# A change to a kernel

A Trainium2 kernel in raw Bass for eight cores. Each change is traced through the code before it is run; then its result is given, and at the end why.

## The inputs

From the reference program:

~~~python
D_MODEL = 2048
BATCH = 32
SEQ = 256
DEPTH = 1
DEC_BATCH = 8
DEC_SEQ = 1024
GRID_W = 64
D_MIX = D_MODEL
D_CHUNK = D_MIX // 2
D_SSM = D_MIX - D_CHUNK
CHUNK = 128
CHUNK_HEADS = 8
CHUNK_HEAD_DIM = D_CHUNK // CHUNK_HEADS
SSM_GROUP = 16
N_SSM_GROUPS = D_SSM // SSM_GROUP
SSM_STATE = 64
D_IN = 2 * D_CHUNK + D_SSM
D_FF = 4 * D_MODEL
N_MOD = 6
EPS = 1e-6
DT_MIN = 1e-3
DT_MAX = 1e-1
def setup_inputs(seed: int = 0) -> dict:
    key = jax.random.key(seed)
    ks = jax.random.split(key, 32)
    f32 = jnp.float32
    nrm = lambda k, shape, s: jax.random.normal(k, shape, f32) * s
    gain = lambda k, shape: 1.0 + 0.02 * jax.random.normal(k, shape, f32)
    lam_im_base = math.pi * jnp.arange(SSM_STATE, dtype=f32)
    return {
        "x_prompt": nrm(ks[0], (BATCH, SEQ, D_MODEL), 1.0),
        "x_sample": nrm(ks[1], (DEC_BATCH, DEC_SEQ, D_MODEL), 1.0),
        "state_ssm": nrm(ks[2], (DEC_BATCH, DEPTH, 2, 2, N_SSM_GROUPS, SSM_STATE), 0.3),
        "c": nrm(ks[3], (DEC_BATCH, D_MODEL), 1.0),
        "c_ctx": nrm(ks[4], (D_MODEL,), 1.0),
        "w_ada": nrm(ks[5], (DEPTH, D_MODEL, N_MOD * D_MODEL), 0.5 * D_MODEL ** -0.5),
        "b_ada": nrm(ks[6], (DEPTH, N_MOD * D_MODEL), 0.02),
        "g_pre_mix": gain(ks[7], (DEPTH, D_MODEL)),
        "w_in": nrm(ks[8], (DEPTH, D_MODEL, D_IN), D_MODEL ** -0.5),
        "chunk_w_s": nrm(ks[9], (DEPTH, CHUNK_HEADS, CHUNK, CHUNK), CHUNK ** -0.5),
        "chunk_b_s": gain(ks[10], (DEPTH, CHUNK_HEADS, CHUNK)),
        "chunk_g_v": gain(ks[11], (DEPTH, D_CHUNK)),
        "ssm_lam_re": -0.5 + 0.01 * jax.random.normal(ks[12], (DEPTH, 2, N_SSM_GROUPS, SSM_STATE), f32),
        "ssm_lam_im": lam_im_base + 0.01 * jax.random.normal(ks[13], (DEPTH, 2, N_SSM_GROUPS, SSM_STATE), f32),
        "ssm_log_dt": jax.random.uniform(ks[14], (DEPTH, 2, N_SSM_GROUPS), f32, math.log(DT_MIN), math.log(DT_MAX)),
        "ssm_b_re": nrm(ks[15], (DEPTH, 2, N_SSM_GROUPS, SSM_STATE, SSM_GROUP), (2 * SSM_GROUP) ** -0.5),
        "ssm_b_im": nrm(ks[16], (DEPTH, 2, N_SSM_GROUPS, SSM_STATE, SSM_GROUP), (2 * SSM_GROUP) ** -0.5),
        "ssm_c_re": nrm(ks[17], (DEPTH, 2, N_SSM_GROUPS, SSM_GROUP, SSM_STATE), 2.0 ** -0.5),
        "ssm_c_im": nrm(ks[18], (DEPTH, 2, N_SSM_GROUPS, SSM_GROUP, SSM_STATE), 2.0 ** -0.5),
        "ssm_d": nrm(ks[19], (DEPTH, D_SSM), 0.5),
        "w_glu": nrm(ks[20], (DEPTH, D_SSM, D_SSM), D_SSM ** -0.5),
        "b_glu": nrm(ks[21], (DEPTH, D_SSM), 0.02),
        "g_out_a": gain(ks[22], (DEPTH, D_CHUNK)),
        "g_out_b": gain(ks[23], (DEPTH, D_SSM)),
        "w_out": nrm(ks[24], (DEPTH, D_MIX, D_MODEL), D_MIX ** -0.5),
        "g_post_mix": gain(ks[25], (DEPTH, D_MODEL)),
        "g_pre_ffn": gain(ks[26], (DEPTH, D_MODEL)),
        "w_ff1": nrm(ks[27], (DEPTH, D_MODEL, D_FF), D_MODEL ** -0.5),
        "w_ff2": nrm(ks[28], (DEPTH, D_FF, D_MODEL), D_FF ** -0.5),
        "g_post_ffn": gain(ks[29], (DEPTH, D_MODEL)),
    }
~~~

## The kernel

This version passes the check below. Parts that the changes do not touch are left out, as marked.

~~~python
import contextlib
import math
import numpy as np
import concourse.bass as bass
import concourse.mybir as mybir
from concourse.bass_utils import run_bass_kernel_spmd
F32 = mybir.dt.float32
BF16 = mybir.dt.bfloat16
I32 = mybir.dt.int32
AF = mybir.ActivationFunctionType
ALU = mybir.AluOpType
AX = mybir.AxisListType
# ... lines 13 to 15 left out
ENGINES = ("pe", "act", "dve", "pool", "sp")
class Count:
    def __init__(self, sem, known, step=1):
        self.sem, self.known, self.step, self.n, self.at = sem, known, step, 0, {}
    def inc(self, inst, name=None):
        self.n += self.step
        inst.then_inc(self.sem, self.step)
        if name is not None:
            self.at[name] = self.n
# ... lines 25 to 32 left out
def build():
# ... lines 34 to 63 left out
    rec1_d = scratch("rec1", [32, 128, 772])
# ... lines 65 to 72 left out
    def words(a, n):
        return SB[:, a:a + n]
    A_HT, A_W, A_V, A_RING, A_WORK, A_MISC = 0, 16384, 24576, 32768, 36864, 50816
    taken = {}
    def carve(base, n):
        o = taken.get(base, 0)
        taken[base] = o + n
        return words(base + o, n)
# ... lines 81 to 94 left out
    BNS = words(A_MISC + taken[A_MISC], 192).rearrange("p (t a b) -> p t a b", t=8, a=4)
# ... lines 96 to 104 left out
    HT = [words(A_HT + u * 8192, 8192).bitcast(BF16).rearrange("p (k n) -> p k n", k=16) for u in range(2)]
    WV = [words(A_W + j * 4096, 4096).bitcast(BF16).rearrange("p (k n) -> p k n", k=16) for j in range(2)]
    VH = words(A_V, 8192).bitcast(BF16).rearrange("p (u h n) -> p u h n", u=2, h=8)
    RINGV = [words(A_RING + i * 1024, 1024).bitcast(BF16).rearrange("p (k n) -> p k n", k=16) for i in range(4)]
    XS = [words((A_W if i < 4 else A_V) + (i % 4) * 2048, 2048) for i in range(8)]
# ... lines 110 to 114 left out
    RINGA = [words(A_RING + i * 1024, 1024) for i in range(4)] + [words(A_W + taken[A_W] - 1024, 1024)]
# ... lines 116 to 134 left out
    YG = [words(A_HT + u * 8192, 8192).rearrange("p (o n) -> p o n", o=8) for u in range(2)]
    YGB = [words(A_W + u * 4096, 4096).bitcast(BF16).rearrange("p (o n) -> p o n", o=8) for u in range(2)]
    WG = words(A_RING, 4096).bitcast(BF16).rearrange("p (k n) -> p k n", k=8)
# ... lines 138 to 146 left out
    WO = [words(a, 4096).bitcast(BF16).rearrange("p (k n) -> p k n", k=16)
          for a in (A_WORK, A_WORK + 4096, A_HT, A_HT + 4096)]
    MO = [words((A_HT if t < 4 else A_WORK) + (t % 4) * 2048, 2048) for t in range(8)]
    A_H1 = A_HT + 8192
    ATV = [words(A_H1, 2048).bitcast(BF16), words(A_H1 + 2048, 2048).bitcast(BF16)]
    AT = [x.rearrange("p (c n) -> p c n", c=4) for x in ATV]
    RT = [words(A_H1 + 4096 + i * 512, 512) for i in range(4)]
    GF = words(A_H1 + 6144, 2048)
    RING2 = [words(A_RING + i * 2048, 2048) for i in range(2)]
    FFP = [words(A_TAIL + i * 2048, 2048).bitcast(BF16) for i in range(3)]
# ... lines 157 to 181 left out
    for (kind, n), need, last in wanted:
# ... lines 183 to 186 left out
        held_by[k], free_at[k] = len(psrc) - 1, last
# ... lines 188 to 202 left out
    def ff2_pieces(G):
        for h in range(2):
            r0 = (G % 16) * 512
            fsrc.append((("ff2", G, h),
                         w_ff2[r0:r0 + 512, h * 1024:(h + 1) * 1024].rearrange("(c p) n -> p c n", p=128)))
    ff1_pieces(0)
    for G in range(NG):
        if G + 1 < NG:
            ff1_pieces(G + 1)
        ff2_pieces(G)
    FIDX = {name: i for i, (name, _) in enumerate(fsrc)}
    sems = {}
    counts = {}
    known = {}
    def C(name, step=1):
        if name not in counts:
            if name not in sems:
                sems[name] = st.enter_context(nc.semaphore(name))
            counts[name] = Count(sems[name], known.get(name, {}), step)
        return counts[name]
    def barrier(e, me):
        mine = C("end_" + me)
        mine.inc(e.drain())
        for other in ENGINES:
            if other != me:
                e.wait_ge(C("end_" + other).sem, mine.n)
    A_G1 = A_HT + 8192
    BRI = carve(A_G1, 2048).rearrange("p (r g h) -> p r g h", r=2, g=64)
    BBR = carve(A_G1, 2048).rearrange("p (r g h) -> p r g h", r=2, g=64)
# ... lines 232 to 238 stand in the diff
    FREQ = carve(A_HT, 512)
    PTA = carve(A_HT, 512)
    PTB = carve(A_HT, 512)
    RSEL = carve(A_HT, 1024)[0:16, :]
    BTS = [carve(A_HT, 1024).bitcast(BF16) for _ in range(2)]
    G64 = [carve(A_HT, 64) for _ in range(20)]
    A_GEN = A_WORK
    taken[A_WORK] = 0
    PW = [carve(A_GEN, 576).rearrange("p (n g) -> p n g", n=9) for _ in range(2)]
    CRI = carve(A_GEN, 2048).rearrange("p (r g h) -> p r g h", r=2, g=64)
    CSB = [carve(A_GEN, 1728).bitcast(BF16).rearrange("p (g d w m) -> p g d w m", g=4, d=2, w=3) for _ in range(2)]
    STRP = [x.bitcast(BF16).rearrange("p (a n) -> p a n", a=2) for x in (carve(A_GEN, 240), FSR[:, 0:240])]
    BXP = carve(A_GEN, 2048).bitcast(BF16).rearrange("p (g r m) -> p g r m", g=64, r=2)
    JUNK = carve(A_GEN, 512).bitcast(BF16)
    DIAG = [carve(A_GEN, 128) for _ in range(4)]
    DDG = carve(A_GEN, 256).rearrange("p (g a h) -> p g a h", g=8, a=2)
    TV = [carve(A_GEN, 576) for _ in range(2)]
    TP = [carve(A_GEN, 576) for _ in range(2)]
    IDX = carve(A_GEN, 129)
    PCOL = carve(A_GEN, 2)
    C2T = carve(A_GEN, 32)
    R8 = carve(A_GEN, 64)
    assert A_GEN + taken[A_GEN] <= A_GEN_END and taken[A_HT] <= 8192 and taken[A_G1] <= 8192
    MAGIC = 12582912.0
    def xload(e, i):
        u, t = divmod(i, 8)
        C("ld_xs%d" % (i % 8), 16).inc(e.dma_start(out=XS[i % 8], in_=x_in[u][t * 128:(t + 1) * 128, :]), i)
    def sp_start(e):
        ld = C("ld_c", 16)
        ld.inc(e.dma_start(out=C2T, in_=c2t_d))
        ld.inc(e.dma_start(out=LAM, in_=lam_d))
        ld.inc(e.dma_start(out=FREQ, in_=idx_d.partition_broadcast(128)))
        ld.inc(e.dma_start(out=PCOL, in_=pos_d))
        ld.inc(e.dma_start(out=IDF, in_=ident_d))
        ld.inc(e.dma_start(out=IDX, in_=idx_d[0:129].partition_broadcast(128)))
        ld.inc(e.dma_start(out=VEC, in_=vec_d))
        ld.inc(e.dma_start(out=RSEL, in_=rsel_d), "small")
        lg = C("ld_g", 16)
        lg.inc(e.dma_start(out=BRI.rearrange("p r g h -> p (r g h)"), in_=bri_d))
        lg.inc(e.dma_start(out=CRI.rearrange("p r g h -> p (r g h)"), in_=cri_d))
        lg.inc(e.dma_start(out=DDG.rearrange("p g a h -> p (g a h)"), in_=ddiag_d))
        lg.inc(e.dma_start(out=H0.rearrange("p g r -> p (g r)"), in_=h0_d), "all")
        for i in range(8):
            xload(e, i)
        dv, ac, pe_, po = C("s_dve"), C("s_act"), C("s_pe"), C("s_pool")
        for gt in range(8):
            e.wait_ge(dv.sem, dv["pos", gt])
            C("st_xpos", 16).inc(e.dma_start(out=xpos_d[gt * 128:(gt + 1) * 128, :], in_=XS[gt]), gt)
            e.wait_ge(ac.sem, ac["bt", gt, 1])
            C("st_bt%d" % (gt % 2), 16).inc(
                e.dma_start(out=rec1_d[4 * gt:4 * gt + 4, :, 0:256].rearrange("g p w -> p g w"),
                            in_=BTS[gt % 2].bitcast(F32).rearrange("p (g w) -> p g w", g=4)), gt)
        xp = C("st_xpos", 16)
# ... lines 292 to 299 stand in the diff
        for gt in range(8):
            e.wait_ge(dv.sem, dv["cs", gt])
            e.wait_ge(po.sem, po["cs", gt])
            e.wait_ge(ac.sem, ac["cs", gt])
            C("st_cs%d" % (gt % 2), 16).inc(e.dma_start(out=rec2_d[4 * gt:4 * gt + 4].rearrange("g p x -> p g x"),
                                                        in_=CSB[gt % 2].rearrange("p g d w m -> p g (d w m)")), gt)
            if gt == 0:
                e.wait_ge(pe_.sem, pe_["T", 1])
                for i in range(12, 16):
                    xload(e, i)
            if gt >= 1:
                strip_store(e, gt - 1)
        strip_store(e, 7)
# ... lines 313 to 321 stand in the diff
        for w in range(4):
            dst = kst_d[8 * gt:8 * gt + 8].rearrange("(a w) h n -> w h a n", w=4)[w]
            C("st_k%d" % (gt % 2), 16).inc(e.dma_start(out=dst, in_=STRP[gt % 2][32 * w:32 * w + 16, :, :]), gt)
    def piece(e, i):
        if i >= len(psrc):
            return
        _, src, k, old, _ = psrc[i]
        if old is not None:
            kind, n = psrc[old][0]
            if kind == "ada" and n < 32:
                used, key = C("s_pe"), ("mod", n)
            elif kind == "ada":
                used, key = C("m_pe"), ("ada", n)
            elif kind == "ub":
                used, key = C("m_pe"), ("ub", n, 3)
            else:
                used, key = C("m_pe"), ("U", n * 4 + 3)
            e.wait_ge(used.sem, used[key])
        elif k == 4:
            pe_ = C("m_pe")
            e.wait_ge(pe_.sem, pe_["v", 15])
        C("piece%d" % k, 16).inc(e.dma_start(out=RINGV[k], in_=src), i)
    def piece_ready(e, name):
        i = PIDX[name]
        k = psrc[i][2]
        ld = C("piece%d" % k, 16)
        e.wait_ge(ld.sem, ld[i])
        return RINGA[k] if name[0] == "ada" else RINGV[k]
    def ada_matmuls(e, n, out):
        wv = piece_ready(e, ("ada", n))
        for i in range(4):
            for kk in range(4):
                mm = e.matmul(out[:, 2 * i:2 * i + 2], lhsT=wv[:, kk, i * 128:(i + 1) * 128], rhs=SCT[:, (n % 4) * 4 + kk, :],
                              start=False, stop=(n % 4 == 3 and n not in range(31) and i == 3 and kk == 3))
        return mm
    def pool_start(e):
        done, dv, ac, ld = C("s_pool"), C("s_dve"), C("s_act"), C("ld_c", 16)
        def tt(out, a, b, op, name=None):
            done.inc(e.tensor_tensor(out=out, in0=a, in1=b, op=op), name)
            e.wait_ge(done.sem, done.n)
        e.wait_ge(ld.sem, ld["small"])
        for i in range(5):
            piece(e, i)
        e.wait_ge(dv.sem, dv["bb"])
        for gt in range(8):
            for d in range(2):
                pr, pi, br, bi = gen_b(gt, d)
                t1, t2 = (x[:, 0:512].rearrange("p (g n h) -> p g n h", g=4, n=8) for x in TP)
                tt(t1, pr, bi, ALU.mult)
                tt(t2, pi, br, ALU.mult)
                if gt >= 2:
                    pe_ = C("s_pe")
                    e.wait_ge(pe_.sem, pe_["bt", gt - 2, 1])
                done.inc(e.tensor_tensor(out=BSB[gt % 2][:, :, d, 1, :].rearrange("p g (n h) -> p g n h", n=8), in0=t1, in1=t2,
                                         op=ALU.add), ("bs", gt))
                e.wait_ge(done.sem, done.n)
            for i in range(5 + 3 * gt, 8 + 3 * gt):
                piece(e, i)
        for i in range(29, 32):
            piece(e, i)
        for c in range(16):
# ... lines 383 to 389 stand in the diff
        for gt in range(8):
            for d in range(2):
                pr, pi, cr, cn = gen_c(gt, d)
                t1, t2 = (x[:, 0:576].rearrange("p (g n h) -> p g n h", g=4, n=9) for x in TP)
                tt(t1, pr, cn, ALU.mult)
                tt(t2, pi, cr, ALU.mult)
                if gt >= 2 and d == 0:
                    cs_free(e, gt)
                done.inc(e.tensor_tensor(out=CSB[gt % 2][:, :, d, 1, :].rearrange("p g (n h) -> p g n h", n=9), in0=t1, in1=t2,
                                         op=ALU.subtract), ("cs", gt))
                e.wait_ge(done.sem, done.n)
            if gt == 4:
                pe_ = C("s_pe")
                e.wait_ge(pe_.sem, pe_["T", 2])
                C("ld_wv0", 16).inc(e.dma_start(out=WV[0], in_=cols(w_in, 1024, 512)), "wv")
            if gt >= 5:
                pool_pieces(e, gt - 4, gt - 3)
        pool_pieces(e, 4, LAG)
    def pool_pieces(e, t0, t1):
        for i in range(32, len(psrc)):
            if t0 <= psrc[i][4] < t1:
                piece(e, i)
        if t0 <= 4 < t1:
            C("ld_wv1", 16).inc(e.dma_start(out=WV[1], in_=cols(w_in, 1536, 512)), "wv")
    def cs_free(e, gt):
        cs, pe_ = C("st_cs%d" % (gt % 2), 16), C("s_pe")
        e.wait_ge(cs.sem, cs[gt - 2])
        e.wait_ge(pe_.sem, pe_["k", gt - 2])
    def gen_b(gt, d):
        p2 = [(x[:, 7::-1, :] if d == 0 else x[:, 0:8, :]).rearrange("p n (g d) -> p d g n", d=2)[:, d, 4 * gt:4 * gt + 4, :]
# ... lines 420 to 429 left out
    def pe_start(e):
        done, ac, dv, po, ld, lg = C("s_pe"), C("s_act"), C("s_dve"), C("s_pool"), C("ld_c", 16), C("ld_g", 16)
# ... lines 432 to 438 left out
        def flip_b(gt):
            e.wait_ge(dv.sem, dv["bs", gt])
            e.wait_ge(po.sem, po["bs", gt])
# ... lines 442 to 449 left out
        def strips(gt):
            e.wait_ge(dv.sem, dv["cs", gt])
            e.wait_ge(po.sem, po["cs", gt])
            if gt >= 1:
                e.wait_ge(dv.sem, dv["strip", gt - 1])
# ... lines 455 to 498 left out
        strips(3)
        turn(3)
        strips(4)
        return strips
    def act_start(e):
        done, dv, pe_, ld = C("s_act"), C("s_dve"), C("s_pe"), C("ld_c", 16)
        e.wait_ge(ld.sem, ld["small"])
        done.inc(e.activation(out=SCT.rearrange("p k v -> p (k v)"), in_=C2T, func=AF.Silu), "sct")
        done.inc(e.activation(out=FREQ, in_=FREQ, func=AF.Exp, scale=-math.log(10000.0) / 512.0), "freq")
        done.inc(e.activation(out=G64[0], in_=LAM[:, 128:192], func=AF.Exp), "dt")
        e.wait_ge(dv.sem, dv["A"])
        done.inc(e.activation(out=G64[3], in_=G64[1], func=AF.Exp), "mag")
        done.inc(e.activation(out=RHO, in_=G64[1], func=AF.Exp, scale=8.0), "rho")
        e.wait_ge(dv.sem, dv["lamturn"])
        done.inc(e.activation(out=G64[5], in_=G64[4], func=AF.Sin, scale=-TWO_PI), "lamsin")
        done.inc(e.activation(out=G64[7], in_=G64[6], func=AF.Sin, scale=-TWO_PI, bias=HPI), "lamcos")
        for name, dst in (("col", POSC), ("row", ROWT)):
            np_ = 128 if name == "col" else 16
            e.wait_ge(dv.sem, dv["turn", name])
            done.inc(e.activation(out=dst[:, 0:512], in_=PTB[0:np_, :], func=AF.Sin, scale=-TWO_PI), ("psin", name))
            e.wait_ge(dv.sem, dv["abs", name])
            done.inc(e.activation(out=dst[:, 512:1024], in_=PTA[0:np_, :], func=AF.Sin, scale=-TWO_PI, bias=HPI[0:np_, :]), name)
        for gt in range(8):
            squares(e, gt)
            for b in range(2):
                e.wait_ge(pe_.sem, pe_["bt", gt, b])
                if gt >= 2:
                    stb = C("st_bt%d" % (gt % 2), 16)
                    e.wait_ge(stb.sem, stb[gt - 2])
                done.inc(e.activation(out=BTS[gt % 2][:, b * 1024:(b + 1) * 1024], in_=PS[2 + b][:, :].bitcast(BF16), func=AF.Copy),
# ... lines 529 to 539 stand in the diff
            done.inc(e.activation(out=tb[:, :, 0, :], in_=TBK[c % 2].rearrange("p (g n) -> p g n", g=4), func=AF.Sin, scale=-TWO_PI,
                                  bias=HPI), ("cos", c))
        start_root(e, 0)
# ... lines 543 to 557 stand in the diff
        if gt >= 2:
            cs_free(e, gt)
        e.wait_ge(dv.sem, dv["cs", gt])
        cb = CSB[gt % 2]
        done.inc(e.activation(out=cb[:, :, :, 2, :], in_=cb[:, :, :, 0, :], func=AF.Copy, scale=-1.0), ("cs", gt))
    def squares(e, i):
        done, dv = C("s_act"), C("s_dve")
        if i < 8:
            e.wait_ge(dv.sem, dv["pos", i])
        else:
            ld = C("ld_xs%d" % (i % 8), 16)
            e.wait_ge(ld.sem, ld[i])
        for h in range(2):
            if i or h:
                e.wait_ge(done.sem, done.n)
            done.inc(e.activation(out=JUNK, in_=XS[i % 8][:, h * 1024:(h + 1) * 1024], func=AF.Square,
                                  accum_out=smcol(2 * i + h)), ("sq", i))
    def start_root(e, q):
        done, dv = C("s_act"), C("s_dve")
        e.wait_ge(dv.sem, dv["ms", q])
        done.inc(e.activation(out=smcol(48 + 4 * q, 4), in_=smcol(32 + 4 * q, 4), func=AF.Sqrt, bias=EPSC, scale=1.0 / 2048.0),
                 ("root", q))
    def turned(e, q, ks):
        done, pe_ = C("s_act"), C("s_pe")
        u, h = divmod(q, 2)
# ... lines 583 to 591 stand in the diff
            done.inc(e.activation(out=HT[u][:, k, h * 512:(h + 1) * 512], in_=PS[(6, 7, 0, 1)[k % 4]][:, :], func=AF.Identity,
                                  scale=SCM[:, k, u:u + 1], bias=MODT[:, k, u:u + 1]), ("ht", q, k))
    def dve_start(e):
        done, ac, pe_, po, ld, lg = C("s_dve"), C("s_act"), C("s_pe"), C("s_pool"), C("ld_c", 16), C("ld_g", 16)
        def step(inst, name=None):
            done.inc(inst, name)
            e.wait_ge(done.sem, done.n)
        def tt(out, a, b, op, name=None):
            step(e.tensor_tensor(out=out, in0=a, in1=b, op=op), name)
        def turns(f, km, name, name2):
            step(e.tensor_scalar(out=km, in0=f, scalar1=MAGIC, scalar2=None, op0=ALU.add))
            step(e.scalar_tensor_tensor(out=f, in0=km, scalar=-MAGIC, in1=f, op0=ALU.add, op1=ALU.subtract), name)
            step(e.scalar_tensor_tensor(out=km, in0=f, scalar=-1.0, in1=f, op0=ALU.mult, op1=ALU.max), name2)
        done.inc(e.memset(ONESF, 1.0))
        done.inc(e.memset(EPSC, EPS))
        done.inc(e.memset(HPI, math.pi / 2))
        done.inc(e.memset(BXP[:, :, :, :], 0.0))
        done.inc(e.memset(PW[0][:, 0, :], 1.0))
        done.inc(e.memset(PW[1][:, 0, :], 0.0))
        e.wait_ge(ld.sem, ld["small"])
        done.inc(e.tensor_copy(out=IDB, in_=IDF))
        DT, A_, TH, MAG, F1, SINB, K1, COSB, DEN, INV, NR, CRr, CIi, TM = G64[0:14]
        LR, LI = LAM[:, 0:64], LAM[:, 64:128]
        e.wait_ge(ac.sem, ac["dt"])
        tt(A_, LR, DT, ALU.mult, "A")
        tt(TH, LI, DT, ALU.mult)
        step(e.tensor_scalar(out=F1, in0=TH, scalar1=1.0 / TWO_PI, scalar2=None, op0=ALU.mult))
        step(e.tensor_scalar(out=K1, in0=F1, scalar1=MAGIC, scalar2=None, op0=ALU.add))
        step(e.scalar_tensor_tensor(out=F1, in0=K1, scalar=-MAGIC, in1=F1, op0=ALU.add, op1=ALU.subtract))
        step(e.scalar_tensor_tensor(out=K1, in0=F1, scalar=-1.0, in1=F1, op0=ALU.mult, op1=ALU.max), "lamturn")
# ... lines 622 to 652 left out
        done.inc(e.tensor_tensor(out=DEN, in0=LR, in1=LR, op=ALU.mult))
        step(e.tensor_tensor(out=TM, in0=LI, in1=LI, op=ALU.mult))
        tt(DEN, DEN, TM, ALU.add)
        done.inc(e.reciprocal(out=INV, in_=DEN))
        step(e.tensor_scalar(out=NR, in0=LBR, scalar1=-1.0, scalar2=None, op0=ALU.add))
        done.inc(e.tensor_tensor(out=CRr, in0=NR, in1=LR, op=ALU.mult))
        step(e.tensor_tensor(out=TM, in0=LBI, in1=LI, op=ALU.mult))
        tt(CRr, CRr, TM, ALU.add)
        done.inc(e.tensor_tensor(out=CRr, in0=CRr, in1=INV, op=ALU.mult))
        done.inc(e.tensor_tensor(out=CIi, in0=LBI, in1=LR, op=ALU.mult))
# ... lines 663 to 696 left out
        e.wait_ge(po.sem, po["bs", 7])
# ... lines 698 to 710 left out
        for gt in range(8):
            for d in range(2):
# ... lines 713 to 716 left out
                if gt >= 2 and d == 0:
                    cs_free(e, gt)
                    e.wait_ge(ac.sem, ac["cs", gt - 2])
                step(e.tensor_tensor(out=CSB[gt % 2][:, :, d, 0, :].rearrange("p g (n h) -> p g n h", n=9), in0=t1, in1=t2,
                                     op=ALU.add), ("cs", gt))
# ... lines 722 to 726 left out
    def dve_strip(e, gt):
        done, pe_ = C("s_dve"), C("s_pe")
# ... lines 729 to 733 left out
        done.inc(e.tensor_copy(out=STRP[gt % 2], in_=pk))
        e.wait_ge(done.sem, done.n)
        done.inc(e.tensor_tensor(out=STRP[gt % 2][:, :, 112:128], in0=pk[:, :, 112:128], in1=DDG[:, gt, :, :], op=ALU.add), ("strip", gt))
    def start_rms(e, q, step):
        done, ac, pe_ = C("s_dve"), C("s_act"), C("s_pe")
        e.wait_ge(ac.sem, ac["sq", 4 * q + 3])
        ss = smcol(8 * q, 8).rearrange("p (t h) -> p t h", h=2)
        done.inc(e.tensor_tensor(out=smcol(32 + 4 * q, 4), in0=ss[:, :, 0], in1=ss[:, :, 1], op=ALU.add), ("ms", q))
# ... lines 742 to 757 left out
    def sp_main(e):
        pe_, ac, dv = C("m_pe"), C("m_act"), C("m_dve")
        def rec1(P):
            if P >= 3:
                e.wait_ge(dv.sem, dv["q", 2 * P - 5])
                po = C("m_pool")
                e.wait_ge(po.sem, po["q", 2 * P - 6])
            C("ld_rec1_%d" % (P % 3), 16).inc(e.dma_start(out=REC1[P % 3], in_=rec1_d[P]), P)
# ... lines 766 to 775 left out
        def shuffle(gt):
            ub = C("st_ub", 16)
# ... lines 778 to 797 left out
                    C("st_y2_%d" % (P % 2), 16).inc(e.dma_start(out=dst, in_=src), P)
        def head_load(h):
            lu = C("ld_u%d" % (h % 3), 16)
            lu.inc(e.dma_start(out=WSTF[h % 3], in_=wst_d[:, h * 128:(h + 1) * 128]))
            lu.inc(e.dma_start(out=BROW[h % 3], in_=brow_d[h * 128:(h + 1) * 128].partition_broadcast(128)), h)
        rec1(0)
        shuffle(0)
        rec1(1)
        toeplitz(0)
        for P in range(3):
            rec2(P)
        rec1(2)
        for t in range(LAG, SLOTS):
            s = t - LAG
            gt, i = divmod(s, 8)
            if i == 4 and gt < 7:
                shuffle(gt + 1)
            if i == 6 and gt < 7:
                toeplitz(gt + 1)
            if s % 2 == 0 and 2 <= s and s // 2 + 2 < 32:
                rec1(s // 2 + 2)
            if s % 2 == 1 and 7 <= s and (s - 7) // 2 + 3 < 32:
                rec2((s - 7) // 2 + 3)
            if s % 2 == 1 and s >= 5:
                store_y((s - 5) // 2)
            if t == 20:
                e.wait_ge(pe_.sem, pe_["v", 15])
                head_load(0)
                head_load(1)
                head_load(2)
# ... lines 828 to 841 stand in the diff
        done, dv, ac, pe_ = C("m_pool"), C("m_dve"), C("m_act"), C("m_pe")
        for t in range(LAG, SLOTS):
            s = t - LAG
            pool_pieces(e, t, t + 1)
            if s % 2 == 0:
                P = s // 2
                e.wait_ge(dv.sem, dv["scan", s])
                if P >= 2:
                    e.wait_ge(pe_.sem, pe_["y", P - 2])
                for w in range(2):
                    done.inc(e.tensor_tensor(out=q_view(s, w), in0=s_view(s), in1=tab(s, w, 0), op=ALU.mult), ("q", s))
            if 32 <= t < 64:
                pool_u(e, t - 32)
            if t == 64:
                pool_acc(e, 31)
                e.wait_ge(pe_.sem, pe_["ada", 95])
                C("ld_wg", 16).inc(e.dma_start(out=WG, in_=cols(w_glu, 0, 1024)), "wg")
    def pool_u(e, r):
        done, dv, ac = C("m_pool"), C("m_dve"), C("m_act")
        e.wait_ge(dv.sem, dv["Z", r])
        e.wait_ge(ac.sem, ac["U", r])
        done.inc(e.tensor_tensor(out=YT[r % 2], in0=YT[r % 2], in1=UTMP[r % 2], op=ALU.mult), ("ya", r))
        if r >= 1:
            pool_acc(e, r - 1)
    def pool_acc(e, r):
        done, ac = C("m_pool"), C("m_act")
        e.wait_ge(ac.sem, ac["sqa", r])
        if r >= 4:
            e.wait_ge(done.sem, done.at.get(("acc", r - 4), done.n))
            done.inc(e.tensor_tensor(out=ACCA[r % 4], in0=ACCA[r % 4], in1=SQA, op=ALU.add), ("acc", r))
    def s_view(s):
        return SST[s % 2].rearrange("p (a t c) -> p a t c", a=4, t=4)[:, :, :, 0:32]
    def tab(s, w, shift):
# ... lines 875 to 879 left out
    def pe_main(e, strips):
# ... lines 881 to 928 left out
        def out(P):
            gt = P // 4
            dv, po, ac = C("m_dve"), C("m_pool"), C("m_act")
# ... lines 932 to 934 left out
            e.wait_ge(po.sem, po["q", 2 * P])
            e.wait_ge(dv.sem, dv["q", 2 * P + 1])
            if P >= 1:
                e.wait_ge(ac.sem, ac["y", P - 1, 1])
            ct = [REC2[P % 3].rearrange("p (d w m) -> p d w m", d=2, w=3)[:, d, :, 16 - 16 * d:144 - 16 * d] for d in range(2)]
            o = (P % 2) * 256
            for g2 in range(2):
                e.matmul(PS[6 + g2][:, o:o + 256], lhsT=KTB[gt % 2][:, 2 * (P % 4) + g2, :], rhs=U2[gt % 2][:, 2 * (P % 4) + g2, :],
                         start=True, stop=False)
            terms = [(d, w, ri) for d in range(2) for w in range(2) for ri in range(2)]
            for n, (d, w, ri) in enumerate(terms):
                cw = {(0, 0): 0, (0, 1): 1, (1, 0): 1, (1, 1): 2}[w, ri]
                for g2 in range(2):
                    rows_ = slice(64 * g2, 64 * g2 + 64)
                    mm = e.matmul(PS[6 + g2][:, o:o + 256], lhsT=ct[d][rows_, cw, :], rhs=QQ[P % 2][rows_, d, w, ri * 256:(ri + 1) * 256],
                                  start=False, stop=(n == 7), tile_position=(64 * g2, 0))
            done.inc(mm, ("y", P))
        def mod(t):
            if t % 4 == 0:
                if t:
                    ac = C("m_act")
                    e.wait_ge(ac.sem, ac["ada", t - 1])
                else:
                    ac = C("s_act")
                    e.wait_ge(ac.sem, ac["bt", 7, 1])
                e.matmul(PS[3][:, 0:8].rearrange("p (k v) -> p k v", v=2), lhsT=IDF,
                         rhs=BADA[:, 32 + t:36 + t].unsqueeze(2).to_broadcast([128, 4, 2]), start=True, stop=False)
            done.inc(ada_matmuls(e, 32 + t, PS[3][:, 0:8]), ("ada", 32 + t))
        ht, bt = C("s_act"), C("s_act")
        e.wait_ge(ht.sem, ht["ht", 3, 15])
        e.wait_ge(bt.sem, bt["bt", 7, 1])
# ... lines 966 to 972 stand in the diff
                v(t)
            elif t < 64:
                uu(t - 32)
            if s >= 0:
                states(s)
                if s % 2 == 0 and s >= 4:
                    out((s - 4) // 2)
            if t < 64:
                mod(t)
            if t < 3:
                strips(5 + t)
        for P in (30, 31):
            out(P)
    def act_main(e):
        done, pe_, dv, po = C("m_act"), C("m_pe"), C("m_dve"), C("m_pool")
        def ub(gt, i):
            u, h = divmod(i, 2)
            if gt >= 1 and i == 0:
                st_ub = C("st_ub", 16)
                e.wait_ge(st_ub.sem, st_ub[gt - 1])
            e.wait_ge(pe_.sem, pe_["ub", gt, i])
            src = bank(("ub", gt, i))[:, :].rearrange("p (n j c) -> p j n c", n=4, j=8)
            dst = UBT[:, :, u, h * 64:(h + 1) * 64].rearrange("p j (n c) -> p j n c", n=4)
            done.inc(e.activation(out=dst, in_=src, func=AF.Copy), ("ub", gt, i))
        def v(s):
            cb, i = divmod(s, 16)
            u, n = divmod(i, 8)
            e.wait_ge(pe_.sem, pe_["v", s])
            p = bank(("v", s))
# ... lines 1002 to 1004 left out
        def uu(r):
            if r >= 2:
                e.wait_ge(po.sem, po["ya", r - 2])
            e.wait_ge(pe_.sem, pe_["U", r])
            done.inc(e.activation(out=UTMP[r % 2], in_=bank(("U", r))[:, :], func=AF.Copy), ("U", r))
        def ya(r):
            h, (u, hf) = r // 4, divmod(r % 4, 2)
            e.wait_ge(po.sem, po["ya", r])
            done.inc(e.activation(out=VH[:, u, h, hf * 512:(hf + 1) * 512], in_=YT[r % 2], func=AF.Copy, scale=GOA[:, h:h + 1]),
                     ("mt", r))
            if r >= 5:
                e.wait_ge(po.sem, po["acc", r - 1])
            done.inc(e.activation(out=ACCA[r % 4] if r < 4 else SQA, in_=YT[r % 2], func=AF.Square), ("sqa", r))
        def decay(s):
            if s >= 2:
                e.wait_ge(dv.sem, dv["scan", s - 2])
            done.inc(e.activation(out=D0[s % 2].rearrange("p (a t c) -> p a t c", a=4, t=4)[:, :, :, 1:33],
                                  in_=ONESF.rearrange("p (t c) -> p t c", t=4).unsqueeze(1).to_broadcast([128, 4, 4, 32]),
                                  func=AF.Copy, scale=RHO[:, s:s + 1]), ("d0", s))
        def gelu(P):
            e.wait_ge(pe_.sem, pe_["y", P])
            if P >= 2:
                sy = C("st_y2_%d" % (P % 2), 16)
                e.wait_ge(sy.sem, sy[P - 2])
            for g2 in range(2):
                done.inc(e.activation(out=Y2[P % 2][:, g2, :], in_=PS[6 + g2][:, (P % 2) * 256:(P % 2) * 256 + 256],
                                      func=AF.Gelu_apprx_tanh), ("y", P, g2))
        def mod(t):
            e.wait_ge(pe_.sem, pe_["ada", 32 + t])
            done.inc(e.activation(out=MODT[:, 29 + t:33 + t, :], in_=PS[3][:, 0:8].rearrange("p (k v) -> p k v", v=2), func=AF.Copy),
                     ("ada", t))
# ... lines 1036 to 1042 stand in the diff
            if ub_of(t):
                ub(*ub_of(t))
            if t < 32:
                v(t)
            elif t < 64:
                uu(t - 32)
            if s >= 4 and s % 2 == 0:
                gelu((s - 4) // 2)
            if t < 64 and t % 4 == 3:
                mod(t)
            if t < 3:
                act_cs(e, 5 + t)
            if t == 31:
                e.wait_ge(dv.sem, dv["msv"])
                done.inc(e.activation(out=smcol(48, 16), in_=smcol(32, 16), func=AF.Sqrt, bias=EPSC, scale=1.0 / 1024.0), "rootv")
            if 33 <= t < 65:
                ya(t - 33)
            if 0 <= s and s + 2 < 64:
                decay(s + 2)
        for P in (30, 31):
            gelu(P)
    def dve_main(e):
        done, pe_, ac, po = C("m_dve"), C("m_pe"), C("m_act"), C("m_pool")
        TMV = TMPP.rearrange("p (r u t c) -> p r u t c", r=2, u=2, t=4)
        VTV = VTL.rearrange("p (a t c) -> p a t c", a=4, t=4)
        VTU = VTL.rearrange("p (r u t c) -> p r u t c", r=2, u=2, t=4)
        def q(s):
            if s % 2:
                P = s // 2
                if P >= 2:
                    e.wait_ge(pe_.sem, pe_["y", P - 2])
                e.wait_ge(done.sem, done.at["scan", s])
                for w in range(2):
                    done.inc(e.tensor_tensor(out=q_view(s, w), in0=s_view(s), in1=tab(s, w, 0), op=ALU.mult), ("q", s))
# ... lines 1077 to 1080 left out
        def step(s):
# ... lines 1082 to 1089 left out
            done.inc(e.tensor_tensor(out=VTV[:, :, :, 1:33], in0=pv, in1=tab(s, 0, 1), op=ALU.mult))
            done.inc(e.tensor_tensor(out=TMPP.rearrange("p (a t c) -> p a t c", a=4, t=4), in0=pv, in1=tab(s, 1, 1), op=ALU.mult),
# ... lines 1092 to 1100 left out
            if s >= 2 and s % 2 == 0:
                e.wait_ge(po.sem, po["q", s - 2])
# ... lines 1103 to 1145 left out
    def yg_load(e, u, q):
        C("ld_yg%d" % (u * 4 + q), 16).inc(
            e.dma_start(out=YG[u][:, 2 * q:2 * q + 2, :], in_=y_d[u, 2 * q:2 * q + 2].rearrange("o p n -> p o n")), "yg")
    def sp_glu(e):
        dv, po = C("glu_dve"), C("glu_pool")
# ... lines 1151 to 1153 left out
        for u in range(2):
            yg_load(e, u, 3)
            if u == 0:
                e.wait_ge(dv.sem, dv["grow"])
                C("st_rows", 16).inc(e.dma_start(out=rows_d.rearrange("w v (k q) -> (w v k) q", q=128), in_=GROW), "rows")
                e.wait_ge(po.sem, po["ns"])
# ... lines 1160 to 1206 left out
        done.inc(e.transpose(out=PS[1][0:64, 0:128], in_=GCOL, identity=IDF), "grow")
# ... lines 1208 to 1227 left out
    def glu_total(e, u):
        done, ac, po = C("glu_pe"), C("glu_act"), C("glu_pool")
        for th in range(2):
            e.wait_ge(ac.sem, ac["mae", 2 * u + th])
            e.wait_ge(po.sem, po["acc", 16 * u + 14 + th])
            done.inc(e.matmul(PS[4 + 2 * u + th][:, :], lhsT=ONESF, rhs=ACCB[2 * u + th], start=True, stop=True), ("mb", u, th))
    def act_glu(e):
        done, pe_, dv, po = C("glu_act"), C("glu_pe"), C("glu_dve"), C("glu_pool")
        e.wait_ge(pe_.sem, pe_["ra"])
        done.inc(e.activation(out=smcol(0, 16), in_=PS[0][:, 0:16], func=AF.Sqrt, bias=EPSC, scale=1.0 / 1024.0), "rr")
# ... lines 1238 to 1267 left out
    def glu_square(e, i):
        done, dv, po = C("glu_act"), C("glu_dve"), C("glu_pool")
# ... lines 1270 to 1272 left out
        if o and i >= 4:
            j = i - 2 if (i - 2) % 16 >= 2 else i - 4 if (i - 4) >= 0 else None
            if j is not None and (j % 16) >= 2:
                e.wait_ge(po.sem, po["acc", j])
# ... lines 1277 to 1279 left out
        done.inc(e.activation(out=SQB[i % 2] if o else ACCB[a], in_=YG[u][:, o, th * 512:(th + 1) * 512], func=AF.Square), ("sqb", i))
# ... lines 1281 to 1290 left out
        done.inc(e.activation(out=MTB[u][:, o, :].rearrange("p (n j c) -> p j n c", n=8, j=8),
                              in_=YG[u][:, o, :].rearrange("p (j n c) -> p j n c", j=8, n=8), func=AF.Copy, scale=GOB[:, o:o + 1]),
                 ("mt", u, o))
# ... lines 1294 to 1299 left out
        done.inc(e.scalar_tensor_tensor(out=SCF, in0=MODT[:, 64:80, :], scalar=1.0, in1=GPF.unsqueeze(2).to_broadcast([128, 16, 2]),
                                        op0=ALU.add, op1=ALU.mult), "scf")
        e.wait_ge(ac.sem, ac["rr"])
        done.inc(e.reciprocal(out=RA, in_=smcol(0, 16)), "RA")
        e.wait_ge(pe_.sem, pe_["grow"])
        done.inc(e.tensor_copy(out=GROW, in_=PS[1][0:64, 0:128]), "grow")
# ... lines 1306 to 1321 left out
        done.inc(e.tensor_copy(out=YGB[u][:, o, :], in_=YG[u][:, o, :]), ("cast", u, o))
# ... lines 1323 to 1331 left out
        done.inc(e.tensor_tensor(out=ysl, in0=ysl, in1=SIGT[i % 2], op=ALU.mult), ("yg", i))
# ... lines 1333 to 1353 left out
        done.inc(e.bn_aggr(out=smcol(col, 2), in_=stats))
        e.wait_ge(done.sem, done.n)
        done.inc(e.scalar_tensor_tensor(out=smcol(col + 2), in0=smcol(col), scalar=smcol(col), in1=smcol(col + 1),
                                        op0=ALU.mult, op1=ALU.add), name)
    def act_root(e, done, col, name):
        done.inc(e.activation(out=smcol(col + 3), in_=smcol(col + 2), func=AF.Sqrt, bias=EPSC[:, 0:1], scale=1.0), name)
    def wo_load(e, j):
        C("ld_wo_%d" % j, 16).inc(e.dma_start(out=WO[j], in_=cols(w_out, j * 512, 512)), "wo")
    def ff_load(e, p):
# ... lines 1363 to 1368 left out
        if p >= 3:
            (k3, G3, h3), _ = fsrc[p - 3]
            used = C("ff1_pe") if k3 == "ff1" else C("ff2_pe")
            e.wait_ge(used.sem, used["last", G3, h3])
# ... lines 1373 to 1384 left out
    def sp_back(e):
        dv, ac, po, pe_ = C("back_dve"), C("back_act"), C("back_pool"), C("back_pe")
# ... lines 1387 to 1429 left out
    def keep_x1(e, i):
        po, sty = C("back_pool"), C("st_y_%d" % (i % 2), 16)
        e.wait_ge(po.sem, po["x1", i])
        sty.inc(e.dma_start(out=xrows(y_out[i // 8], i % 8), in_=XT[i % 2][:, :]), ("res", i))
    def load_x1(e, n, t):
        C("ld_x_%d" % (t % 2), 16).inc(e.dma_start(out=XF[t % 2][:, :], in_=xrows(y_out[n], t)), ("fin", n, t))
    def store_y(e, n, t):
        po, sty = C("ffn_pool"), C("st_y_%d" % (t % 2), 16)
        e.wait_ge(po.sem, po["y", n, t])
        sty.inc(e.dma_start(out=xrows(y_out[n], t), in_=XF[t % 2][:, :]), ("fin", n, t))
# ... lines 1440 to 1462 left out
        done.inc(e.tensor_tensor(out=XF[t % 2][:, :], in0=XF[t % 2][:, :], in1=MO[t], op=ALU.add), ("y", n, t))
# ... lines 1464 to 1510 left out
    def pe_ff1(e, G):
# ... lines 1512 to 1517 left out
        for i in range(8):
# ... lines 1519 to 1530 left out
            if i % 4 == 3:
                done.at["last", G, i // 4] = done.n
# ... lines 1533 to 1536 left out
    def pe_ff2(e, G):
        done, ac, dv = C("ff2_pe"), C("ffn_act"), C("ffn_dve")
        e.wait_ge(dv.sem, dv["sq", G, 7])
        for n, (t, nb) in enumerate(ff2_order(G)):
# ... lines 1541 to 1552 left out
            if G % 16 != 15 and n == 15:
                done.at["last", G, 0] = done.n
        done.at["last", G, 0] = done.at.get(("last", G, 0), done.n)
        done.at["last", G, 1] = done.n
# ... lines 1557 to 1642 left out
    def dve_back(e):
# ... lines 1644 to 1647 left out
        for i in range(17):
# ... lines 1649 to 1664 left out
            if i < 16:
                po = C("back_pool")
                e.wait_ge(po.sem, po["x1", i])
# ... lines 1668 to 1684 left out
    def dve_sq(e, G, ii):
        done, ac, p2 = C("ffn_dve"), C("ffn_act"), C("ff2_pe")
        for i in ii:
            cc, th = divmod(i, 2)
            if i == 0 and G >= 2:
                e.wait_ge(p2.sem, p2["last", G - 2, 1])
# ... lines 1691 to 1710 left out
        if G == 31:
            dve_fin(e, 1, 7)
    def dve_fin_stat(e, n, t):
        done = C("ffn_dve")
        e.wait_ge(done.sem, done.n)
        for c4 in range(4):
            done.inc(e.bn_stats(out=BNS[:, t, c4, :], in_=MO[t][:, c4 * 512:(c4 + 1) * 512]))
        dve_stat(e, done, BNS[:, t, :, :].rearrange("p a b -> p (a b)"), 4, 16 + t * 8, ("ms", n, t))
    def dve_fin(e, n, t):
        done, ac, gf = C("ffn_dve"), C("ffn_act"), C("ld_gf", 16)
        col = 16 + t * 8
        if t == 0:
            e.wait_ge(gf.sem, gf[n])
        e.wait_ge(ac.sem, ac["root", n, t])
        done.inc(e.reciprocal(out=smcol(col + 4), in_=smcol(col + 3)))
        e.wait_ge(done.sem, done.n)
        done.inc(e.scalar_tensor_tensor(out=MO[t], in0=MO[t], scalar=smcol(col + 4), in1=GF[:, :], op0=ALU.mult,
                                        op1=ALU.mult), ("fin", n, t))
    def prog_pe(e):
        strips = pe_start(e)
        pe_main(e, strips)
        barrier(e, "pe")
        pe_glu(e)
        pe_back(e)
    def prog_act(e):
        act_start(e)
        act_main(e)
        barrier(e, "act")
        act_glu(e)
# ... lines 1740 to 1760 stand in the diff
        sp_back(e)
    programs = (prog_pe, prog_act, prog_dve, prog_pool, prog_sp)
    for prog in programs:
        prog(DryEngine())
    known.update({name: c.at for name, c in counts.items()})
    counts.clear()
    with nc.Block() as block:
        block.tensor(prog_pe)
        block.scalar(prog_act)
        block.vector(prog_dve)
        block.gpsimd(prog_pool)
        block.sync(prog_sp)
    st.close()
    return nc
PERM128 = np.arange(128).reshape(16, 8).T.reshape(-1)
PERM = (np.arange(8)[:, None] * 128 + PERM128[None, :]).reshape(-1)
def _consts():
    q = np.arange(128)
    pos = np.zeros((128, 2), np.float32)
    pos[:, 0] = PERM128 % 64
    pos[0:16, 1] = np.arange(16)
    rsel = np.zeros((16, 1024), np.float32)
    rsel[PERM // 64, np.arange(1024)] = 1.0
    return dict(k_ident=np.eye(128, dtype=np.float32), k_idx=np.arange(512, dtype=np.float32), k_pos=pos, k_rsel=rsel)
def _states(a):
    rest = a.shape[3:]
    a = a.reshape((2, 32, 2, 64) + rest)
    a = a.transpose((2, 3, 1, 0) + tuple(range(4, 4 + len(rest))))
    return np.ascontiguousarray(a.reshape((128, 64) + rest))
# ... lines 1790 to 1842 left out
~~~

## The check

Each version is built for the chip and then run in the instruction-level simulator with its race detector on. The run must end, and the outputs must be finite and agree with the reference within bounds. A version can fail by a data race, a semaphore race, a deadlock, NaN or inf, wrong values, a read of memory that it has not written, or a refusal by the build. The simulator fills memory that was never written with NaN and refuses most reads of bytes that still belong to an earlier tile. The race detector takes semaphore waits and drains, with what follows from them, as order. Queue order serves between TensorE's matmuls and transposes, except in the row-tile case below; on another engine it does not order a compute instruction's write after an earlier compute instruction's read, whatever the distance. It also counts as data races, when nothing orders them, two engines on one PSUM bank and 32-partition quadrant, reads included; two matmuls from different row tiles of one tiling mode into one bank and quadrant; and two Pool instructions in which different Q7 cores both read or both write the same 16 partitions, the cores being counted from each operand's start partition. A wait on an engine's compute instruction covers its earlier compute instructions. Most reads of SBUF or PSUM bytes last written under another tensor's name are refused, padding included.

## Change 1, to the kernel above

~~~diff
--- before.py
+++ after.py
@@ -232,7 +232,7 @@
     BSB = [carve(A_G1, 1024).bitcast(BF16).rearrange("p (g d r m) -> p g d r m", g=4, d=2, r=2) for _ in range(2)]
     TBF = [words(A_G1 + i * 516, 516) for i in range(2)]
     TBK = [words(A_G1 + 1032 + i * 516, 516) for i in range(2)]
-    TAB = [words(A_G1 + 2064 + i * 1032, 1032).rearrange("p (g w n) -> p g w n", g=4, w=2) for i in range(2)]
+    TAB = [words(A_G1 + 2064 + i * 1032, 1032).rearrange("p (g w n) -> p g w n", g=4, w=2) for i in range(4)]
     LAM = carve(A_HT, 192)
     POSC = carve(A_HT, 1024)
     ROWT = carve(A_HT, 1024)[0:16, :]
@@ -292,8 +292,8 @@
         e.wait_ge(xp.sem, xp[7])
         for c in range(16):
             e.wait_ge(ac.sem, ac["cos", c])
-            C("st_tab%d" % (c % 2), 16).inc(e.dma_start(out=rec1_d[2 * c:2 * c + 2, :, 256:772].rearrange("g p w -> p g w"),
-                                                        in_=TAB[c % 2].rearrange("p (a g) w n -> p a (g w n)", a=2)), c)
+            C("st_tab%d" % (c % 4), 16).inc(e.dma_start(out=rec1_d[2 * c:2 * c + 2, :, 256:772].rearrange("g p w -> p g w"),
+                                                        in_=TAB[c % 4].rearrange("p (a g) w n -> p a (g w n)", a=2)), c)
         e.wait_ge(pe_.sem, pe_["T", 0])
         for i in range(8, 12):
             xload(e, i)
@@ -313,9 +313,14 @@
         ac_m, ub = C("m_act"), C("st_ub", 16)
         e.wait_ge(ac_m.sem, ac_m["ub", 0, 3])
         ub.inc(e.dma_start(out=ub_d[0], in_=UBT.rearrange("p j u c -> p (j u c)")), 0)
-        for name in ("st_bt0", "st_bt1", "st_tab0", "st_tab1", "st_cs0", "st_cs1", "st_k0", "st_k1", "st_ub"):
+        for name in ("st_bt0", "st_bt1", "st_tab0", "st_tab1", "st_tab2", "st_tab3", "st_cs0", "st_cs1", "st_k0", "st_k1", "st_ub"):
             c = C(name, 16)
             e.wait_ge(c.sem, c.n)
+        C("gen_sp").inc(e.drain(), "gen")
+    def gen_done(e):
+        for name, last in (("s_pe", ("k", 7)), ("s_act", ("cs", 7)), ("s_dve", ("strip", 7)), ("s_pool", ("cs", 7)), ("gen_sp", "gen")):
+            c = C(name)
+            e.wait_ge(c.sem, c[last])
     def strip_store(e, gt):
         dv = C("s_dve")
         e.wait_ge(dv.sem, dv["strip", gt])
@@ -383,7 +388,7 @@
             e.wait_ge(ac.sem, ac["cos", c])
             for w, dst in ((0, TFC), (1, TFS)):
                 done.inc(e.tensor_copy(out=dst[:, c * 16:c * 16 + 16].rearrange("p (g s) -> p g s", g=4),
-                                       in_=TAB[c % 2][:, :, w, 32:129:32]), ("tf", c))
+                                       in_=TAB[c % 4][:, :, w, 32:129:32]), ("tf", c))
         for i in range(32, len(psrc)):
             if psrc[i][4] < 0:
                 piece(e, i)
@@ -529,11 +534,11 @@
                          ("bt", gt, b))
         for c in range(16):
             e.wait_ge(dv.sem, dv["tturn", c])
-            if c >= 2:
-                tab, po = C("st_tab%d" % (c % 2), 16), C("s_pool")
-                e.wait_ge(tab.sem, tab[c - 2])
-                e.wait_ge(po.sem, po["tf", c - 2])
-            tb = TAB[c % 2]
+            if c >= 4:
+                tab, po = C("st_tab%d" % (c % 4), 16), C("s_pool")
+                e.wait_ge(tab.sem, tab[c - 4])
+                e.wait_ge(po.sem, po["tf", c - 4])
+            tb = TAB[c % 4]
             done.inc(e.activation(out=tb[:, :, 1, :], in_=TBF[c % 2].rearrange("p (g n) -> p g n", g=4), func=AF.Sin, scale=-TWO_PI),
                      ("sin", c))
             e.wait_ge(dv.sem, dv["tabs", c])
@@ -543,15 +548,20 @@
         turned(e, 0, range(16))
         act_cs(e, 0)
         start_root(e, 1)
-        turned(e, 1, range(16))
-        for q in (2, 3):
-            for t in range(4):
-                squares(e, 4 * q + t)
-            act_cs(e, 2 * q - 3)
-            start_root(e, q)
-            if q == 2:
-                act_cs(e, 2)
-            turned(e, q, range(16))
+        for n in range(4):
+            turned(e, 1, range(4 * n, 4 * n + 4))
+            if n:
+                squares(e, 7 + n)
+        squares(e, 11)
+        act_cs(e, 1)
+        start_root(e, 2)
+        act_cs(e, 2)
+        for n in range(4):
+            turned(e, 2, range(4 * n, 4 * n + 4))
+            squares(e, 12 + n)
+        act_cs(e, 3)
+        start_root(e, 3)
+        turned(e, 3, range(16))
         act_cs(e, 4)
     def act_cs(e, gt):
         done, dv = C("s_act"), C("s_dve")
@@ -583,9 +593,9 @@
         for k in ks:
             e.wait_ge(pe_.sem, pe_["t", q, k])
             if q in (0, 2) and k == 0:
-                for name in (("st_bt0", "st_bt1") if q == 0 else ("st_tab0", "st_tab1")):
-                    c = C(name, 16)
-                    e.wait_ge(c.sem, c[(6 if q == 0 else 14) + int(name[-1])])
+                for n in range(2 if q == 0 else 4):
+                    c = C("st_bt%d" % n if q == 0 else "st_tab%d" % n, 16)
+                    e.wait_ge(c.sem, c[6 + n if q == 0 else 12 + n])
                 if q == 2:
                     po = C("s_pool")
                     e.wait_ge(po.sem, po["tf", 15])
@@ -828,14 +838,13 @@
             if t >= 37 and t % 4 == 1 and t < 57:
                 e.wait_ge(dv.sem, dv["Z", t - 34])
                 head_load((t - 25) // 4)
-            if t == 66:
+            if t in (67, 71):
                 e.wait_ge(pe_.sem, pe_["U", 31])
                 for k in range(2):
                     sy = C("st_y2_%d" % k, 16)
                     e.wait_ge(sy.sem, sy[24 + k])
-                for u in range(2):
-                    for q in range(3):
-                        yg_load(e, u, q)
+                for u, q in ((0, 0), (0, 1)) if t == 67 else ((0, 2), (1, 0), (1, 1), (1, 2)):
+                    yg_load(e, u, q)
         for P in (30, 31):
             store_y(P)
     def pool_main(e):
@@ -966,7 +975,7 @@
         for t in range(SLOTS):
             s = t - LAG
             if s == 0:
-                barrier(e, "pe")
+                gen_done(e)
             if ub_of(t):
                 ub(*ub_of(t))
             if t < 32:
@@ -1036,7 +1045,7 @@
         for t in range(SLOTS):
             s = t - LAG
             if s == 0:
-                barrier(e, "act")
+                gen_done(e)
                 e.wait_ge(dv.sem, dv["pads"])
                 decay(0)
                 decay(1)
@@ -1740,21 +1749,21 @@
         act_back(e)
     def prog_dve(e):
         dve_start(e)
-        barrier(e, "dve")
+        gen_done(e)
         dve_main(e)
         barrier(e, "dve")
         dve_glu(e)
         dve_back(e)
     def prog_pool(e):
         pool_start(e)
-        barrier(e, "pool")
+        gen_done(e)
         pool_main(e)
         barrier(e, "pool")
         pool_glu(e)
         pool_back(e)
     def prog_sp(e):
         sp_start(e)
-        barrier(e, "sp")
+        gen_done(e)
         sp_main(e)
         barrier(e, "sp")
         sp_glu(e)
~~~

### Trace

1. The hunks in order.
 - TAB goes from 2 to 4 buffers of 1032 words, at A_G1+2064.
 - SP stores the tables from TAB[c%4] on st_tab0..3.
 - The SP tail waits on all four, then increments gen_sp from a drain. New gen_done waits on s_pe, s_act, s_dve, s_pool and gen_sp.
 - Pool's tf copies read TAB[c%4].
 - ACT's table loop frees a slot at c-4.
 - ACT interleaves squares 8..15 with turned(1) and turned(2).
 - turned waits for four table stores at q=2.
 - SP's six yg loads are split over t=67 and t=71.
 - The first barrier becomes gen_done on all five engines.

2. TAB space. BRI takes A_G1+0..2048, BBR 2048..4096, BSB[0] 4096..5120 and BSB[1] 5120..6144. TAB[0] is 2064..3096, TAB[1] 3096..4128, TAB[2] 4128..5160 and TAB[3] 5160..6192. The end is below 8192, and words 6144..6192 have no carved owner in the listing.
 - Does TAB[2] overwrite BSB while PE still reads it? ACT's loop before the tables does `e.wait_ge(pe_.sem, pe_["bt", gt, b])` up to gt=7, b=1. The flips have read BSB by then, and PE had waited for both producers' `("bs", gt)`.
 - BBR feeds those same producers, so its reads end before "bs" 7 too. TBF and TBK stay in 0..2064. The overlap is ordered by ("bt",7,1).

3. Slot rotation. For c=0..3 ACT needs only tturn and tabs, and the slots hold dead generator data. At c=4 it waits for st_tab0 at tab[0]=16 and tf 0, the two readers of TAB[0]. At c=9 it waits for tab[5] on st_tab1, value 32, and tf 5. At c=15 it waits for tab[11] on st_tab3, value 48, and tf 11.
 - Can two DMAs on one semaphore be in flight? Store c follows `ac["cos", c]`, and ACT wrote that slot only after store c-4 counted in full. The Trainium skill's DMA page warns about a shared count with two DMAs in flight; here each semaphore has one.
 - TBF and TBK are still double, and DVE's reuse waits are in left-out lines. ACT formerly waited for st_tab c-2, but that wait protected TAB. A DVE wait on cos c-2 would be unaffected; the deciding line is not printed.

4. turned at q=0 uses n=0,1: st_bt0 at c[6] and st_bt1 at c[7], as before. At q=2 n=0..3 gives st_tab0..3 at c[12]..c[15], and 12+n is congruent to n mod 4, so every key exists. HT[1] covers all of A_G1. Its first write is behind all sixteen table stores and tf 15, and store 15 itself waited for cos 15, so ACT's last reads of TBF and TBK are ordered as well.

5. Squares moved into turned. New ACT order: ht(1,0..3), ht(1,4..7), sq 8, ht(1,8..11), sq 9, ht(1,12..15), sq 10, sq 11, cs 1, root 2.
 - Does squares(8) wait on something that needs later ACT work? Its load follows SP's wait for T 0, which the earlier turned(0) releases. No cycle there.
 - squares(12) follows ht(2,0..3). Its load is issued at SP gt=0 after T 1, cs 0 and act_cs(0), all independent of q=2 completion. DVE's start_rms(2) needs sq 11, which precedes root 2 on ACT; start_rms(3) needs sq 15, which precedes root 3.
 - Each JUNK write waits for `done.n`, so the write-after-write is closed. smcol columns 16..31 are the same as before. The act_cs sequence 0,1,2,3,4 is unchanged against its neighbours. This move holds.

6. SP tail. The loop over names waits for the final c.n of each store, the four st_tab at 64 each, before the drain that increments gen_sp. rec1_d, rec2_d, kst_d and ub_d therefore hold landed data before SP's own loads. The wait for `ac_m["ub", 0, 3]` was there before. Three more semaphores are added; the whole total is not printed, yet the Trainium skill gives 256 per core and the named families stay well below that.

7. gen_done against barrier. Removed: the drain of each engine but SP, and the order of ACT's and PE's work after `("ub", 0, 3)`, up to t=LAG-1, before other engines' main parts.
 - Generator buffers in A_WORK: CSB is read by PE up to ("k",7), by ACT up to ("cs",7) and by SP stores under "gen". STRP is written by DVE up to ("strip",7) and stored under "gen". DDG and TV end with DVE, TP with Pool ("cs",7), which the d=1 trip names last. JUNK ends before ACT's cs 7.
 - Each engine also waits on its own semaphore, so its own earlier reads are covered, not merely queued.
 - TFC and TFS come from Pool tf, before Pool cs 7; RHO is ACT's own.

8. Does early main work share bytes with what starts after gen_done? ACT's ub, v and mod at t<LAG write UBT, VH and MODT and read banks of PE's ub, v and ada. UBT's reuse waits for st_ub. Loads into REC1, REC2 and KTB, DVE's pads and Pool's q start after gen_done. ACT's decay also waits for "pads". PE's states banks against ACT's bank() reads rest on left-out lines; the same slot loop runs ub, v and states together at t>LAG with no barrier, so the waits must be per bank there, and the first trips are less shielded only if rotation differs. This is a residual possibility without a printed fault.

9. Deadlock. The waits of gen_done are a subset of what the barrier required. PE reaches ("k",7) at t=2, ACT ("cs",7) at t=2, both before s=0. SP's gen needs ub 0,3, which ACT issued before its former barrier. All engines lose exactly one barrier, so the end_ counts of the second one match at 1 on every printed path.

10. The yg loads. s runs to 63, since `gelu` leaves P=30,31 to the tail, so SLOTS is 64+LAG. Is t=71 in range? That needs LAG of at least 8; LAG is left out. At old t=66 the wait for P=25 needed s of at least 55, so LAG is at most 11. If LAG were 7 the last four loads would vanish and the glu stage would hang; nothing printed indicates 7.
 - Each trip keeps the waits for U 31 and sy[24], sy[25]. Quarters 0..2 read gt 0..5, that is P=0..23. gelu(P) waits for store P-2, so 24 and 25 having landed implies 22 and 23. Later loading cannot hit HT, as U 31 is waited for. Six loads in all are issued, each once.

11. The weighing. No printed line gives a certain fault. The riskiest new access is main-phase writing over generator buffers after gen_done; it is closed by the last-use names ("k",7), ("cs",7), ("strip",7) and "gen". The TAB overlap with BSB is closed by ("bt",7,1). What remains is the unseen LAG and the bank rotation at the first s=0 slots. The forecast is that the version passes, with a data race as the likeliest alternative.

Verdict before the run: it passes the check (chance of passing: 82 in 100).

### Result

The version passed the check. It also gave the right result on a Trainium2 chip.

## Why change 1 passed

A near version deadlocked:

~~~text
DeadlockException: Deadlock detected!
simulate(): machine quiescent with 5 timeline(s) still parked — deadlock:
  Core 0: SP is stuck at I-28871 (EventSemaphore, just after kernel.py:808): end_pe (Sem128) is 1 and must be >= 2. Everything found on this core that adds to it has run; PE I-5726 (Drain, just after kernel.py:958) is the last in program order.
  Core 0: PE is stuck at I-5754 (EventSemaphore, just before kernel.py:1232): glu_dve (Sem134) is 8 and must be >= 9. DVE I-22535 (TensorCopy, kernel.py:1331) would add 1, but comes 1 instruction after I-22534, where DVE is stuck; 84 more instructions would add to it.
[cut]
~~~

From that version to this one:

~~~diff
--- before.py
+++ after.py
@@ -317,7 +317,7 @@
             c = C(name, 16)
             e.wait_ge(c.sem, c.n)
-        C("end_sp").inc(e.drain(), "gen")
+        C("gen_sp").inc(e.drain(), "gen")
     def gen_done(e):
-        for name, last in (("s_pe", ("k", 7)), ("s_act", ("cs", 7)), ("s_dve", ("strip", 7)), ("s_pool", ("cs", 7)), ("end_sp", "gen")):
+        for name, last in (("s_pe", ("k", 7)), ("s_act", ("cs", 7)), ("s_dve", ("strip", 7)), ("s_pool", ("cs", 7)), ("gen_sp", "gen")):
             c = C(name)
             e.wait_ge(c.sem, c[last])
~~~

The place easiest to break is the counter behind the new "gen" drain. `barrier` increments its own `end_` counter and then makes the engine wait until every other engine's counter reaches `mine.n`. That works only if all five counters have the same number of increments. With `C("gen_sp").inc(e.drain(), "gen")` the drain has its own semaphore, each engine calls `barrier` once, and every count is 1.

In the near version the drain incremented `C("end_sp")`. SP's later `barrier(e, "sp")` then made `mine.n` 2, so SP waited for `end_pe` to reach 2. The message shows exactly this: "end_pe (Sem128) is 1 and must be >= 2", and everything that adds to it has run, PE's I-5726 Drain being the last.

The other engines need only 1 from `end_sp`, which "gen" already supplied, so their barrier no longer covered SP's later work. PE and DVE are reported in later code: PE needs `glu_dve` 9, and DVE is stuck at I-22534, likely for a `yg_load` of quarter 3 that SP never issues.

The rule is from the code. Generator reuse is kept by `gen_done`'s last-use names, including `("k", 7)` and "gen".

The trace in hindsight. The forecast was right. Step 9 decided it: every engine loses one barrier, so the `end_` counts match at 1. The near version broke precisely that equality. Step 9 did not ask whether the new drain shared an `end_` name, though step 6 had named `gen_sp` as a separate semaphore. Step 3 on reuse of TBF and TBK, step 8 on bank rotation and step 10 on LAG rested on left-out lines. The pass settles the first two for this run of the checker, and shows that t=71 is reached, so LAG is at least 8 given SLOTS = 64+LAG.

To carry over. When a barrier that compares each engine's own count with the others' is partly replaced by point waits, check that the new signal does not increment one of the barrier's counters, since one extra increment makes its owner wait for counts the others never reach.
